# A change to a kernel

A Trainium2 kernel in Tile. Each change is traced through the code before it is run; then its result is given, and at the end why.

## The inputs

From the reference program:

~~~python
D_MODEL = 1024
BATCH = 1
SEQ = 256
DEPTH = 1
DEC_BATCH = 1
DEC_SEQ = 2048
PAST_LEN = 128
GRID_W = 64
HEAD_DIM = 64
EPS = 1e-6
NA_HEADS = 4
NA_WIN_ROWS = 8
NA_WIN_COLS = 16
NA_QCOLS = 16
NA_KCOLS = 32
S5_WIDTH = 256
S5_GROUP = 16
S5_GROUPS = S5_WIDTH // S5_GROUP
S5_STATE = 64
S5_DT_MIN = 1e-3
S5_DT_MAX = 1e-1
GQA_Q_HEADS = 4
GQA_KV_HEADS = 2
GQA_BLOCK = 128
ROPE_THETA = 10000.0
ROPE_AXIS_DIM = HEAD_DIM // 2
HGRN_HEADS = 4
HGRN_DK = 64
HGRN_DV = 64
HGRN_CHUNK = 64
MEM_TOKENS = 256
XA_HEADS = 4
XA_HEAD_DIM = 64
XA_W = XA_HEADS * XA_HEAD_DIM
D_FF = 2816
CONV_W = 3
NA_W = NA_HEADS * HEAD_DIM
GQA_W = GQA_Q_HEADS * HEAD_DIM
GQA_KV_W = GQA_KV_HEADS * HEAD_DIM
HGRN_KW = HGRN_HEADS * HGRN_DK
HGRN_W = HGRN_HEADS * HGRN_DV
MIX_W = NA_W + S5_WIDTH + GQA_W + HGRN_W
IN_SPLITS = (NA_W, NA_W, NA_W, S5_WIDTH, GQA_W, GQA_KV_W, GQA_KV_W, HGRN_KW, HGRN_KW, HGRN_KW, HGRN_W, HGRN_W)
IN_W = sum(IN_SPLITS)
~~~

The reference program's inputs, by name, type and shape:

~~~text
x_prompt: float32 [1, 256, 1024]
x_sample: float32 [1, 2048, 1024]
mem_prompt: float32 [1, 256, 1024]
mem_sample: float32 [1, 256, 1024]
norm_mix_w: float32 [1, 1024]
w_in: float32 [1, 1024, 2816]
na_rpb: float32 [1, 4, 15, 31]
s5_lambda_re: float32 [1, 2, 16, 64]
s5_lambda_im: float32 [1, 2, 16, 64]
s5_log_dt: float32 [1, 2, 16]
s5_b_re: float32 [1, 2, 16, 64, 16]
s5_b_im: float32 [1, 2, 16, 64, 16]
s5_c_re: float32 [1, 2, 16, 16, 64]
s5_c_im: float32 [1, 2, 16, 16, 64]
s5_d: float32 [1, 256]
s5_glu_w: float32 [1, 256, 256]
s5_glu_b: float32 [1, 256]
gqa_q_norm_w: float32 [1, 64]
gqa_k_norm_w: float32 [1, 64]
hgrn_lower_bound: float32 [1, 256]
mix_out_norm_w: float32 [1, 1024]
w_out: float32 [1, 1024, 1024]
norm_xattn_w: float32 [1, 1024]
norm_mem_w: float32 [1, 1024]
xattn_w_q: float32 [1, 1024, 256]
xattn_w_kv: float32 [1, 1024, 512]
xattn_w_o: float32 [1, 256, 1024]
norm_ffn_w: float32 [1, 1024]
ffn_w_up: float32 [1, 1024, 5632]
ffn_conv_w: float32 [1, 3, 2816]
ffn_conv_b: float32 [1, 2816]
ffn_w_down: float32 [1, 2816, 1024]
final_norm_w: float32 [1024]
~~~

## The kernel

This version passes the check below. Parts that the changes do not touch are left out, as marked.

~~~python
import math
from contextlib import ExitStack
import numpy as np
import concourse.bacc as bacc
import concourse.bass as bass
import concourse.tile as tile
from concourse import mybir
from concourse.bass_utils import run_bass_kernel_spmd
from concourse.masks import make_identity
F32 = mybir.dt.float32
F32R = mybir.dt.float32r
I32 = mybir.dt.int32
# ... lines 13 to 16 left out
PSUM = bass.MemoryType.PSUM
DRAM = bass.MemoryType.DRAM
P = 128
T_S, T_P = 2048, 256
T = T_S + T_P
NB = T // P
D = 1024
KD = D // P
EPS = 1e-6
TG = 384
NTG = T // TG
BPG = TG // P
C_QA, C_KA, C_VA, C_UB, C_QC, C_KC, C_VC, C_QD, C_ZF, C_ZB, C_VD, C_GD = (
    0, 256, 512, 768, 1024, 1280, 1408, 1536, 1792, 2048, 2304, 2560)
W_ORDER = [("kv", C_KC), ("qc", C_QC), ("zf", C_ZF), ("zb", C_ZB), ("gd", C_GD),
           ("ub", C_UB), ("qd", C_QD), ("vd", C_VD), ("qa", C_QA), ("ka", C_KA), ("va", C_VA)]
NG = len(W_ORDER)
N_PRE = 5
D_FF = 2816
NF = D_FF // P
MEM = 512
# ... lines 38 to 40 left out
def f32(ap):
    return ap.bitcast(F32)
class K:
    def __init__(self, tc, io, ctx):
        self.tc = tc
        self.nc = tc.nc
        self.io = io
        self.const = ctx.enter_context(tc.tile_pool(name="const", bufs=1))
        self.dram = ctx.enter_context(tc.tile_pool(name="dram", bufs=1, space=DRAM))
        nc = self.nc
        self.ident = self.const.tile([P, P], F32, name="ident")
        make_identity(nc, self.ident)
        d = self.dram
        self.s = {}
        for n, shape in (
            ("qaT", [2, P, T]), ("kaT", [2, P, T]), ("va", [T, 256]),
            ("ub", [2, P, 8, 2, T // 16]),
            ("qT", [2, P, T]), ("ff", [2, P, T]), ("kf", [2, P, T]), ("fb", [2, P, T]), ("kb", [2, P, T]),
            ("vd", [T, 256]), ("sg", [T, 256]),
            ("qr", [T, 256]), ("kr", [T, 128]), ("vc", [T, 128]),
            ("mix", [T, D]), ("x2", [T, D]),
        ):
            self.s[n] = d.tile(shape, F32, name="s_" + n)
        self.hT = [[d.tile([P, KD, TG], F32, name=f"s_h{i}_{g}") for g in range(NTG)] for i in range(2)]
    def rsqrt(self, pool, v, n, tag):
# ... lines 66 to 74 left out
        for _ in range(3):
            nc.vector.tensor_tensor(out=t, in0=y, in1=y, op=ALU.mult)
            nc.vector.tensor_tensor(out=t, in0=t, in1=h, op=ALU.mult)
            nc.vector.scalar_tensor_tensor(out=y, in0=t, scalar=1.5, in1=y, op0=ALU.add, op1=ALU.mult)
        return y
    def split_weights(self, raw, hi, lo, cols, eng_lo):
        nc = self.nc
        for c in range(0, cols, 1024):
            w = min(1024, cols - c)
            nc.scalar.activation(out=hi[:, c:c + w], in_=raw[:, c:c + w], func=AF.Copy)
            eng_lo.tensor_tensor(out=lo[:, c:c + w], in0=raw[:, c:c + w], in1=f32(hi)[:, c:c + w],
                                 op=ALU.subtract)
    def mm3(self, out, lh, ll, rh, rl, first, last):
        mm = self.nc.tensor.matmul
# ... lines 89 to 94 stand in the diff
    sl = slice(col0, col0 + n)
    for c in range(KD):
        pt = psum.tile([P, n], F32, tag="tr", name="tr")
        for b, x in enumerate(xs):
            nc.tensor.transpose(pt[:, b * P:(b + 1) * P], x[:, c * P:(c + 1) * P], k.ident)
        nc.scalar.activation(out=hi[:, c, sl], in_=pt, func=AF.Copy, scale=w_sb[:, c:c + 1])
        nc.vector.scalar_tensor_tensor(out=lo[:, c, sl], in0=pt, scalar=w_sb[:, c:c + 1],
                                       in1=f32(hi)[:, c, sl], op0=ALU.mult, op1=ALU.subtract)
def rms_scale(k, xs, outs, xp, small, tag):
    nc = k.nc
    nb = len(xs)
# ... lines 106 to 113 left out
def load_split(k, wp, io_ap, bufs=2):
    nc = k.nc
    raw = wp.tile([P, KD, 256], F32, tag="raw", name="raw", bufs=1)
    nc.sync.dma_start(out=raw, in_=io_ap)
    wh = wp.tile([P, KD, 256], F32R, tag="wh", name="wh", bufs=bufs)
    wl = wp.tile([P, KD, 256], F32R, tag="wl", name="wl", bufs=bufs)
    fl = "p a b -> p (a b)"
    k.split_weights(raw.rearrange(fl), wh.rearrange(fl), wl.rearrange(fl), KD * 256, nc.gpsimd)
    return wh, wl
def stage_pre(k):
    nc, tc, io, s = k.nc, k.tc, k.io, k.s
    with ExitStack() as ctx:
        cp = ctx.enter_context(tc.tile_pool(name="a_c", bufs=1))
        wp = ctx.enter_context(tc.tile_pool(name="a_w", bufs=1))
        hp = ctx.enter_context(tc.tile_pool(name="a_h", bufs=2))
        xp = ctx.enter_context(tc.tile_pool(name="a_x", bufs=5))
        op = ctx.enter_context(tc.tile_pool(name="a_o", bufs=3))
        sm = ctx.enter_context(tc.tile_pool(name="a_s", bufs=2))
        pst = ctx.enter_context(tc.tile_pool(name="a_pt", bufs=2, space=PSUM))
        psm = ctx.enter_context(tc.tile_pool(name="a_pm", bufs=6, space=PSUM))
        w_sb = cp.tile([P, KD], F32, name="a_nw")
        nc.sync.dma_start(out=w_sb, in_=io["norm_mix"])
        qw = cp.tile([P, 64], F32, name="a_qw")
        nc.sync.dma_start(out=qw, in_=io["qn_w"])
        kw = cp.tile([P, 64], F32, name="a_kw")
        nc.sync.dma_start(out=kw, in_=io["kn_w"])
        cs = cp.tile([P, NB, 2, 32], F32, name="a_cs")
        nc.sync.dma_start(out=cs, in_=io["rope"])
        ws = None
        for tg in range(NTG):
            xs = []
            for b in range(BPG):
                xt = xp.tile([P, D], F32, tag="x", name="x")
                nc.sync.dma_start(out=xt, in_=io["x"][(tg * BPG + b) * P:(tg * BPG + b + 1) * P, :])
                xs.append(xt)
            if ws is None:
                ws = [load_split(k, wp, io["w_in"][j], bufs=N_PRE) for j in range(N_PRE)]
            hi = hp.tile([P, KD, TG], F32R, tag="hhi", name="hhi")
            lo = hp.tile([P, KD, TG], F32R, tag="hlo", name="hlo")
            rms_scale(k, xs, xs, xp, sm, "a")
            transpose_split(k, xs, hi, lo, w_sb, pst)
# ... lines 155 to 184 stand in the diff
    for m in range(2):
        ps = psm.tile([P, TG], F32, tag="mm", name="mm")
# ... lines 187 to 192 stand in the diff
                                  ps.rearrange("p (k h j) -> p k h j", h=2, j=8))
            nc.sync.dma_start(out=s["ub"][m, :, :, :, tg * (TG // 16):(tg + 1) * (TG // 16)], in_=ut)
            continue
        if nm in ("zf", "zb"):
            for sc, dst in ((1.0, "f"), (-1.0, "k")):
                o = op.tile([P, TG], F32, tag="o", name="o")
                nc.scalar.activation(out=o, in_=ps, func=AF.Sigmoid, scale=sc)
                nc.sync.dma_start(out=s[dst + nm[1]][m, :, tsl], in_=o)
            continue
        o = op.tile([P, TG], F32, tag="o", name="o")
        if nm == "qa":
            nc.vector.tensor_scalar(out=o, in0=ps, scalar1=0.125, scalar2=None, op0=ALU.mult)
        else:
            nc.vector.tensor_copy(o, ps)
        nc.sync.dma_start(out=s[{"qa": "qaT", "ka": "kaT", "qd": "qT"}[nm]][m, :, tsl], in_=o)
def in_proj_tm(k, nm, tg, hi, lo, wh, wl, op, sm, psm, qw, kw, cs):
    nc, s = k.nc, k.s
    o = op.tile([P, BPG, 256], F32, tag="ot", name="ot")
    for b in range(BPG):
        ps = psm.tile([P, 256], F32, tag="mm", name="mm")
# ... lines 213 to 218 stand in the diff
            nc.vector.tensor_tensor(out=o[:, b, :], in0=ps, in1=sig, op=ALU.mult)
        else:
            nc.vector.tensor_copy(o[:, b, :], ps)
    t0 = tg * TG
    def rows(t, c0=0, c1=256):
        return s[t][t0:t0 + TG, c0:c1].rearrange("(b p) c -> p b c", p=P)
    if nm in ("va", "vd", "gd"):
        nc.sync.dma_start(out=rows("sg" if nm == "gd" else nm), in_=o)
        return
    nh = 4 if nm == "qc" else 2
    if nm == "kv":
        nc.sync.dma_start(out=rows("vc", 0, 128), in_=o[:, :, 128:256])
    x = o[:, :, :nh * 64].rearrange("p b (h e) -> p b h e", e=64)
    w = qw if nm == "qc" else kw
    sq = op.tile([P, BPG, nh, 64], F32, tag="t1" + nm, name="sq", bufs=1)
    nc.scalar.activation(out=sq, in_=x, func=AF.Square)
    ss = sm.tile([P, BPG, nh], F32, tag="ss" + nm, name="ss")
# ... lines 236 to 238 left out
    r = k.rsqrt(sm, ssf, BPG * nh, "r" + nm).rearrange("p (b h) -> p b h", b=BPG)
    nc.vector.tensor_tensor(out=x, in0=x, in1=r.unsqueeze(3).to_broadcast([P, BPG, nh, 64]), op=ALU.mult)
    nc.gpsimd.tensor_tensor(out=x, in0=x, in1=w.unsqueeze(1).unsqueeze(1).to_broadcast([P, BPG, nh, 64]),
                            op=ALU.mult)
    tb = tg * BPG
    cos = cs[:, tb:tb + BPG, 0, :]
    sin = cs[:, tb:tb + BPG, 1, :]
    t1 = op.tile([P, BPG, nh, 2, 32], F32, tag="t1" + nm, name="t1", bufs=1)
    t2 = op.tile([P, BPG, nh, 2, 32], F32, tag="t2" + nm, name="t2", bufs=1)
    xh = x.rearrange("p b h (f e) -> p b h f e", f=2)
    for f in range(2):
        nc.vector.tensor_tensor(out=t1[:, :, :, f, :], in0=xh[:, :, :, f, :],
                                in1=cos.unsqueeze(2).to_broadcast([P, BPG, nh, 32]), op=ALU.mult)
        nc.gpsimd.tensor_tensor(out=t2[:, :, :, f, :], in0=xh[:, :, :, 1 - f, :],
                                in1=sin.unsqueeze(2).to_broadcast([P, BPG, nh, 32]), op=ALU.mult)
# ... lines 254 to 256 left out
    nc.sync.dma_start(out=rows("qr" if nm == "qc" else "kr", 0, nh * 64),
                      in_=t1.rearrange("p b h f e -> p b (h f e)"))
def na_rows():
    out = []
    for base, rows in ((0, T_S // GRID), (T_S // GRID, T_P // GRID)):
        win = min(8, rows)
        for r in range(rows):
            r0 = min(max(r - win // 2, 0), rows - win)
            out.append((base + r, base + r0, win, r0 - r + 7))
    return out
def stage_na(k, ctx, side=None):
    nc, tc, io, s = k.nc, k.tc, k.io, k.s
    NR = T // GRID
    ip = ctx.enter_context(tc.tile_pool(name="na_i", bufs=1, side=side))
    qp = ctx.enter_context(tc.tile_pool(name="na_q", bufs=2, side=side))
    wp = ctx.enter_context(tc.tile_pool(name="na_w", bufs=3, side=side))
    sm = ctx.enter_context(tc.tile_pool(name="na_s", bufs=4, side=side))
    ps_s = ctx.enter_context(tc.tile_pool(name="na_ps", bufs=2, space=PSUM, side=side))
    ps_t = ctx.enter_context(tc.tile_pool(name="na_pt", bufs=2, space=PSUM, side=side))
    ps_o = ctx.enter_context(tc.tile_pool(name="na_po", bufs=1, space=PSUM, side=side))
# ... lines 277 to 281 left out
    for hp in range(2):
        kt = ip.tile([P, T], F32, tag="kt", name="kt")
        nc.sync.dma_start(out=kt, in_=s["kaT"][hp])
        bt = ip.tile([P, 15, 64], F32, tag="bt", name="bt")
        nc.sync.dma_start(out=bt, in_=io["na_bias"][hp])
        cols = slice(P * hp, P * hp + P)
        ve = ip.tile([P, NB, P], F32, tag="ve", name="ve")
        nc.sync.dma_start(out=ve, in_=s["va"][:, cols].rearrange("(b p) c -> p b c", p=P))
        vo = ip.tile([P, NB - 1, P], F32, tag="vo", name="vo")
        nc.sync.dma_start(out=vo, in_=s["va"][64:T - 64, cols].rearrange("(b p) c -> p b c", p=P))
        rows = na_rows()
        for r4 in range(0, NR, 4):
            bd = bds[turn % 3]
            turn += 1
            for hs in (UP, DN):
                nc.sync.dma_start(out=bd[hs, :, hs], in_=s["qaT"][hp, hs, r4 * 64:r4 * 64 + 256]
# ... lines 298 to 301 left out
            for j in range(4):
                r, r0, win, dr0 = rows[r4 + j]
                n = win * 64
                ps = ps_s.tile([P, 512], F32, tag="s", name="s")
# ... lines 306 to 308 left out
                mx = sm.tile([P, 1], F32, tag="mx", name="mx")
                nc.vector.tensor_tensor_reduce(
                    sb[:, :n], bt[:, dr0:dr0 + win, :].rearrange("p a b -> p (a b)"), ps[:, :n],
                    scale=1.0, scalar=-3e38, op0=ALU.add, op1=ALU.max, accum_out=mx)
                nm = sm.tile([P, 1], F32, tag="nm", name="nm")
                nc.vector.tensor_scalar(out=nm, in0=mx, scalar1=-1.0, scalar2=None, op0=ALU.mult)
                pe = wp.tile([P, 512], F32, tag="pe", name="pe")
                nc.scalar.activation(out=pe[:, :n], in_=sb[:, :n], func=AF.Exp, bias=nm,
                                     accum_out=sums[:, j:j + 1])
                pt = ps_t.tile([P, 4, P], F32, tag="pt", name="pt")
                nt = n // P
                for i in range(nt):
                    nc.tensor.transpose(pt[:, i, :], pe[:, i * P:(i + 1) * P], k.ident)
                pT = wp.tile([P, 4, P], F32, tag="pT", name="pT")
                if j % 2 == 0:
                    nc.scalar.activation(out=pT[:, :nt], in_=pt[:, :nt], func=AF.Copy)
                else:
                    nc.vector.tensor_copy(pT[:, :nt], pt[:, :nt])
# ... lines 327 to 330 left out
            rs = sm.tile([P, 4], F32, tag="rs", name="rs")
            nc.vector.reciprocal(out=rs, in_=sums)
            for h in range(2):
                hs = slice(64 * h, 64 * h + 64)
                nc.vector.tensor_tensor(out=oa[hs], in0=po[hs, :, hs],
                                        in1=rs[hs, :].unsqueeze(2).to_broadcast([64, 4, 64]), op=ALU.mult)
            for h, hs in enumerate((UP, DN)):
                c0 = 128 * hp + 64 * h
                nc.sync.dma_start(out=s["mix"][r4 * 64:r4 * 64 + 256, c0:c0 + 64]
                                  .rearrange("(r q) c -> q r c", q=64), in_=oa[hs])
def stage_hgrn(k, ctx, side=None):
    nc, tc, io, s = k.nc, k.tc, k.io, k.s
    cp = ctx.enter_context(tc.tile_pool(name="hg_c", bufs=1, side=side))
    pp = ctx.enter_context(tc.tile_pool(name="hg_p", bufs=1, side=side))
    lp = ctx.enter_context(tc.tile_pool(name="hg_l", bufs=2, side=side))
    wp = ctx.enter_context(tc.tile_pool(name="hg_w", bufs=2, side=side))
    ps_a = ctx.enter_context(tc.tile_pool(name="hg_pa", bufs=2, space=PSUM, side=side))
    ps_b = ctx.enter_context(tc.tile_pool(name="hg_pb", bufs=1, space=PSUM, side=side))
    masks = cp.tile([P, 7, P], U32, name="hg_m")
    nc.sync.dma_start(out=masks, in_=io["hg_mask"])
    kz = [[cp.tile([P, TG], F32, name=f"kz{i}_{h}") for h in range(2)] for i in range(3)]
# ... lines 352 to 354 left out
    for hp in range(2):
        hgrn_pair(k, hp, masks, kz, pp, lp, wp, ps_a, ps_b)
def hgrn_pair(k, hp, masks, kz, pp, lp, wp, ps_a, ps_b):
    nc, s = k.nc, k.s
    cols = slice(P * hp, P * hp + P)
# ... lines 360 to 362 left out
    kv = pp.tile([P, 2, NB, 64], F32, tag="kvs", name="kvs")
# ... lines 364 to 370 left out
    for g in range(NTG):
        tsl = slice(g * TG, (g + 1) * TG)
        ld = {}
        for n, src in (("q", "qT"), ("f1", "ff"), ("k1", "kf"), ("f0", "fb"), ("k0", "kb")):
            ld[n] = lp.tile([P, TG], F32, tag="ld" + n, name="ld" + n)
            nc.sync.dma_start(out=ld[n], in_=s[src][hp, :, tsl])
# ... lines 377 to 381 left out
        qqs.append(qq)
        atts.append(att)
        kd = kz[turn[0] % 3]
        turn[0] += 1
        for h, hs in enumerate(heads):
# ... lines 387 to 394 left out
        while m <= 64:
# ... lines 396 to 398 left out
            ks = kz[turn[0] % 3]
            turn[0] += 1
            for h, hs in enumerate(heads):
                nc.scalar.activation(out=halves(ks[h][hs])[:, :, 0, :], in_=halves(kk[1][hs])[:, :, 0, :], func=AF.Copy)
                nc.scalar.activation(out=halves(ks[h][hs])[:, :, 1, :], in_=halves(kk[0][hs])[:, :, 1, :], func=AF.Copy)
            pa = ps_a.tile([P, 2, 4, P], F32, tag="pa", name="pa")
            def mixed(b):
                base = qq[:, 0, b * P:b * P + P]
                return bass.AP(tensor=base.tensor, offset=base.offset,
                               ap=[list(base.ap[0]), [2 * m, P // (2 * m)], [TG + m, 2], [1, m]])
# ... lines 409 to 431 left out
        for d in range(2):
            pt = ps_b.tile([P, BPG, P], F32, tag="pb", name="pt")
# ... lines 434 to 442 left out
    first, last = (0, T_S // P), (T_S // P - 1, NB - 1)
# ... lines 444 to 450 left out
    for g in range(NTG):
        sd = wp.tile([P, 2, BPG, P], F32, tag="sd", name="sd")
        nc.gpsimd.memset(sd, 0.0)
        c0, c1 = g * BPG, (g + 1) * BPG
# ... lines 455 to 492 left out
NK = T // 16
NKS = T_S // 16
def s5_tables(k, tp, bp):
    nc, io = k.nc, k.io
    V = nc.vector
    def t(name, shape=(P, G5)):
        return tp.tile(list(shape), F32, name="s5_" + name)
# ... lines 500 to 544 left out
    sn, cs = t("sn"), t("cs")
# ... lines 546 to 554 left out
        ts(cs, cs, a, op0=ALU.add)
# ... lines 556 to 592 left out
    V.reciprocal(out=den, in_=den)
    are, aim = asc[0][:, 1, :], asc[1][:, 1, :]
    ts(nre, are, -1.0, op0=ALU.add)
    cr, ci = t("cr"), t("ci")
# ... lines 597 to 627 left out
    while m < NKS:
        cmul(V, [a[:, :, m:2 * m] for a in rot], [a[:, :, 0:m] for a in rot],
             [x.unsqueeze(2).to_broadcast([P, G5, m]) for x in w], [x[:, :, :m] for x in rtm])
# ... lines 631 to 639 left out
def stage_s5(k, ctx, side=None):
# ... lines 641 to 643 left out
    tp = ctx.enter_context(tc.tile_pool(name="s5_t", bufs=1, side=side))
    bp = ctx.enter_context(tc.tile_pool(name="s5_b", bufs=1, side=side))
    b2 = ctx.enter_context(tc.tile_pool(name="s5_b2", bufs=2, side=side))
    psp = ctx.enter_context(tc.tile_pool(name="s5_ps", bufs=3, space=PSUM, side=side))
# ... lines 648 to 650 left out
def s5_batch(k, gb, tb, kts, bp, b2, psp):
# ... lines 652 to 665 left out
    cv = [tb["craw"][:, i, gs, :].unsqueeze(2).to_broadcast([P, n, 18, 16]) for i in range(2)]
    pv = [a[:, gs, :].unsqueeze(3).to_broadcast([P, n, 18, 16]) for a in tb["pc"]]
# ... lines 668 to 671 left out
    bv = [a[:, gs, 0:16].unsqueeze(3).to_broadcast([P, n, 16, 8]) for a in tb["bb"]]
    tg = [bp.tile([P, n, 16, 8], F32, tag=f"tmg{i}", name=f"bt{i}") for i in range(2)]
    for h in range(2):
        pv = [a[:, gs, 8 * h:8 * h + 8].unsqueeze(2).to_broadcast([P, n, 16, 8]) for a in tb["pb"]]
        cmul(G, [a[:, :, h] for a in ba], bv, pv, tg)
    kp = [psp.tile([P, 16, 16], F32, tag="ps", name="kp") for _ in range(2)]
# ... lines 678 to 690 left out
    for i in range(n):
        base = kts[gb, 32 * i:32 * i + 16, :]
        for z, m0 in enumerate((15, 23, 7)):
# ... lines 694 to 696 left out
    for i in range(n):
        pt = psp.tile([P, 2, 2, P], F32, tag="ps", name="pt")
        for h in range(2):
            for ri in range(2):
                nc.tensor.transpose(pt[:, h, ri, :], ba[ri][:, i, h].rearrange("p c j -> p (c j)"), k.ident)
        nc.scalar.activation(out=lb[:, i], in_=pt, func=AF.Copy)
    e = [b2.tile([P, n, NK], F32, tag=f"e{i}", name=f"e{i}") for i in range(2)]
    rho = bp.tile([P, n, NK], F32, tag="rho", name="rho")
    V.tensor_copy(rho, tb["rho"][:, gs].unsqueeze(2).to_broadcast([P, n, NK]))
# ... lines 706 to 710 left out
    px = [psp.tile([P, 2, 256], F32, tag="ps", name="px") for _ in range(2)]
# ... lines 712 to 736 left out
        py = psp.tile([P, 2, NK], F32, tag="ps", name="py")
# ... lines 738 to 748 left out
def stage_s5_glu(k, ctx, side=None):
    tc = k.tc
    gp = ctx.enter_context(tc.tile_pool(name="s5_g", bufs=1, side=side))
    g2 = ctx.enter_context(tc.tile_pool(name="s5_g2", bufs=2, side=side))
    psm = ctx.enter_context(tc.tile_pool(name="s5_pg", bufs=2, space=PSUM, side=side))
    pst = ctx.enter_context(tc.tile_pool(name="s5_pt", bufs=1, space=PSUM, side=side))
    s5_glu(k, k.yb, gp, g2, psm, pst)
def s5_glu(k, yb, gp, g2, psm, pst):
    nc, io, s = k.nc, k.io, k.s
# ... lines 758 to 764 left out
    for ct in range(2):
# ... lines 766 to 775 left out
        h.append(y)
    o = [gp.tile([P, T], F32, name=f"o{m}") for m in range(2)]
    for g in range(NTG):
        sl = slice(g * TG, (g + 1) * TG)
        for m in range(2):
            ps = psm.tile([P, TG], F32, tag="g", name="ps")
# ... lines 782 to 784 left out
            t = g2.tile([P, TG], F32, tag="tg", name="tg")
# ... lines 786 to 793 left out
    for q in range(18):
        pt = pst.tile([P, 256], F32, tag="t", name="pt")
        for m in range(2):
            if q < 16:
                c0 = (q % 8) * 2 * NK + (q // 8) * NK
                src = o[m][:, c0:c0 + P]
            else:
                src = cp[:, m, q - 16].rearrange("p j k -> p (j k)")
            nc.tensor.transpose(pt[:, m * P:(m + 1) * P], src, k.ident)
        dst = ot[:, q, :] if q < 16 else op_[:, q - 16, :]
        nc.scalar.activation(out=dst, in_=pt, func=AF.Copy, scale=0.25)
    nc.sync.dma_start(out=s["mix"][0:T_S, 256:512].rearrange("(k q) c -> k q c", q=16), in_=ot)
    for hh in range(2):
        nc.sync.dma_start(out=s["mix"][T_S:T, 256:512].rearrange("(k h j) c -> h j k c", h=2, j=8)[hh],
                          in_=op_[:, hh, :])
def stage_gqa(k, ctx, side=None):
    nc, tc = k.nc, k.tc
    pp = ctx.enter_context(tc.tile_pool(name="gq_p", bufs=1, side=side))
# ... lines 812 to 833 stand in the diff
    for dup in range(2):
        nc.sync.dma_start(out=x[:, :n, dup, :], in_=src[b0 * P:(b0 + n) * P, c0:c0 + 64]
                          .rearrange("(b p) c -> p b c", p=P))
    pt = ps_t.tile([P, 4, P], F32, tag="t", name="pt")
    for b in range(n):
        nc.tensor.transpose(pt[:, b, :], x[:, b].rearrange("p a c -> p (a c)"), k.ident)
    return pt.rearrange("p a b -> p (a b)")[:, :n * P]
def gqa_keys(k, kv, pools):
    nc, s = k.nc, k.s
    pp, wp, sm, ps_m, ps_s, ps_o, ps_t = pools
    va = pp.tile([P, NB, P], F32R, tag="va", name="va")
    vb = pp.tile([P, NB, P], F32R, tag="vb", name="vb")
    nc.gpsimd.memset(f32(va)[:, :, 64:128], 1.0)
    nc.gpsimd.memset(f32(vb)[:, :, 64:128], 0.0)
    ks = pp.tile([P, T], F32R, tag="ks", name="ks")
    ka = pp.tile([P, T], F32R, tag="ka", name="ka")
    nc.gpsimd.memset(f32(ka)[DN, :], 0.0)
# ... lines 851 to 856 stand in the diff
        nc.vector.tensor_tensor(out=ka[UP, sl], in0=pf[UP], in1=f32(ks)[UP, sl], op=ALU.subtract)
    for b0 in range(0, NB, 6):
        vr = wp.tile([P, 6, 64], F32, tag="vr", name="vr", bufs=1)
        nc.sync.dma_start(out=vr, in_=s["vc"][b0 * P:(b0 + 6) * P, 64 * kv:64 * kv + 64]
                          .rearrange("(b p) c -> p b c", p=P))
# ... lines 862 to 868 stand in the diff
    q0, nq, k0, nk = chunk
# ... lines 870 to 891 stand in the diff
        m1 = sm.tile([P, 4], F32, tag="m1", name="m1")
# ... lines 893 to 898 stand in the diff
                         start=True, stop=True)
    nc.scalar.activation(out=qa[DN, :nq], in_=pb.rearrange("p a b -> p (a b)")[DN, :nq], func=AF.Copy, scale=-1.0)
    yield qs, qa
def gqa_main(k, kv, keys, h, chunk, prep, pools):
    nc, s = k.nc, k.s
    pp, wp, sm, ps_m, ps_s, ps_o, ps_t = pools
    q0, nq, k0, nk = chunk
    ks, ka, va, vb = keys
# ... lines 907 to 913 stand in the diff
        nc.tensor.matmul(ps[:, :nq], lhsT=ka[:, ksl], rhs=qa[:, :nq], start=False, stop=True)
        pe = wp.tile([P, 512], F32, tag="pe", name="pe")
        nc.scalar.activation(out=pe[:, :nq], in_=ps[:, :nq], func=AF.Exp)
        ph = wp.tile([P, 512], F32R, tag="ph", name="ph")
        nc.vector.tensor_copy(ph[:, :nq], pe[:, :nq])
# ... lines 919 to 941 stand in the diff
        wp = ctx.enter_context(tc.tile_pool(name="m_w", bufs=1))
        kt = wp.tile([P, 2, MEM], F32, name="m_kt")
        vt = wp.tile([P, MEM // P, 256], F32, name="m_vt")
        with ExitStack() as c2:
            mid_memory(k, kt, vt, c2)
        wts = {}
        with ExitStack() as c2:
            rp = c2.enter_context(tc.tile_pool(name="m_r", bufs=3))
            for n, kt_, cols in (("w_out", KD, D), ("xq", KD, 256), ("xo", 2, D)):
                hi = wp.tile([P, kt_, cols], F32R, name="m_h" + n)
                lo = wp.tile([P, kt_, cols], F32R, name="m_l" + n)
                step = 1024 // cols
                for i in range(0, kt_, step):
# ... lines 955 to 957 left out
                    k.split_weights(raw.rearrange(fl), hi[:, i:i + step].rearrange(fl),
                                    lo[:, i:i + step].rearrange(fl), 1024, nc.gpsimd)
                wts[n] = (hi, lo)
# ... lines 961 to 964 left out
        hp = ctx.enter_context(tc.tile_pool(name="m_h", bufs=1))
        xp = ctx.enter_context(tc.tile_pool(name="m_x", bufs=4))
        ap = ctx.enter_context(tc.tile_pool(name="m_a", bufs=2))
        sm = ctx.enter_context(tc.tile_pool(name="m_s", bufs=2))
        ps_t = ctx.enter_context(tc.tile_pool(name="m_pt", bufs=2, space=PSUM))
        ps_m = ctx.enter_context(tc.tile_pool(name="m_pm", bufs=2, space=PSUM))
        ps_s = ctx.enter_context(tc.tile_pool(name="m_ps", bufs=2, space=PSUM))
        for g in range(NTG):
            mid_group(k, g, wts, mw, xw, kt, vt, hp, xp, ap, sm, ps_t, ps_m, ps_s)
def mid_memory(k, kt, vt, ctx):
    nc, tc, io = k.nc, k.tc, k.io
    xp = ctx.enter_context(tc.tile_pool(name="mm_x", bufs=4))
    sm = ctx.enter_context(tc.tile_pool(name="mm_s", bufs=1))
    ps = ctx.enter_context(tc.tile_pool(name="mm_p", bufs=3, space=PSUM))
# ... lines 979 to 984 left out
    for b in range(MEM // P):
        x = xp.tile([P, D], F32, tag="x", name="x")
        nc.sync.dma_start(out=x, in_=io["mem"][b * P:(b + 1) * P, :])
        xs.append(x)
    rms_scale(k, xs, xs, xp, sm, "mm")
    for c in range(KD):
        pt = ps.tile([P, MEM], F32, tag="t", name="pt")
        for b, x in enumerate(xs):
            nc.tensor.transpose(pt[:, b * P:(b + 1) * P], x[:, c * P:(c + 1) * P], k.ident)
        nc.scalar.activation(out=mt[:, c, :], in_=pt, func=AF.Copy, scale=w[:, c:c + 1])
# ... lines 995 to 1005 left out
def mid_group(k, g, wts, mw, xw, kt, vt, hp, xp, ap, sm, ps_t, ps_m, ps_s):
    nc, io, s = k.nc, k.io, k.s
# ... lines 1008 to 1011 left out
    for b in range(BPG):
        x = xp.tile([P, D], F32, tag="mx", name="mx", bufs=3)
        nc.sync.dma_start(out=x, in_=s["mix"][rows[b], :])
        gt = ap.tile([P, 256], F32, tag="sg", name="sg", bufs=3)
        nc.sync.dma_start(out=gt, in_=s["sg"][rows[b], :])
# ... lines 1017 to 1020 left out
        xs.append(x)
        sgs.append(gt)
# ... lines 1023 to 1033 left out
    hi = hp.tile([P, KD, TG], F32R, tag="hi", name="hi")
    lo = hp.tile([P, KD, TG], F32R, tag="lo", name="lo")
    transpose_split(k, xs, hi, lo, mw, ps_t)
    x1 = []
    wh, wl = wts["w_out"]
    for b in range(BPG):
# ... lines 1040 to 1042 left out
        for n in range(2):
            ns = slice(512 * n, 512 * n + 512)
            ps = ps_m.tile([P, 512], F32, tag="m", name="ps")
            for c in range(KD):
                k.mm3(ps, hi[:, c, bs], lo[:, c, bs], wh[:, c, ns], wl[:, c, ns], c == 0, c == KD - 1)
            V.tensor_tensor(out=x[:, ns], in0=x[:, ns], in1=ps, op=ALU.add)
        x1.append(x)
    xn = [xp.tile([P, D], F32, tag="mx", name="xn", bufs=3) for _ in range(BPG)]
    rms_scale(k, x1, xn, xp, sm, "m1")
    hi = hp.tile([P, KD, TG], F32R, tag="hi", name="hi")
    lo = hp.tile([P, KD, TG], F32R, tag="lo", name="lo")
    transpose_split(k, xn, hi, lo, xw, ps_t)
    qt = ap.tile([P, 2, TG], F32, tag="qt", name="qt")
    wh, wl = wts["xq"]
    for m in range(2):
        ps = ps_m.tile([P, TG], F32, tag="m", name="ps")
        ms = slice(m * P, (m + 1) * P)
        for c in range(KD):
            k.mm3(ps, wh[:, c, ms], wl[:, c, ms], hi[:, c, :], lo[:, c, :], c == 0, c == KD - 1)
# ... lines 1062 to 1065 left out
    for m in range(2):
        pT = ap.tile([P, 2, 2, TG], F32, tag="pT", name="pT")
        for b in range(BPG):
            m0 = 0 if (g * BPG + b) * P < T_S else 256
            ps = ps_s.tile([P, 2, 512], F32, tag="s", name="ps")
            for h, hs in enumerate(heads):
                nc.tensor.matmul(ps[:, h, :256], lhsT=qt[hs, m, b * P:(b + 1) * P], rhs=kt[hs, m, m0:m0 + 256],
                                 start=True, stop=True)
            mx = sm.tile([P, 2], F32, tag="mx", name="mx")
            V.tensor_reduce(out=mx, in_=ps[:, :, :256], axis=AX.X, op=ALU.max)
            V.tensor_scalar(out=mx, in0=mx, scalar1=-1.0, scalar2=None, op0=ALU.mult)
            pe = ap.tile([P, 2, 256], F32, tag="pe", name="pe")
            su = sm.tile([P, 2], F32, tag="su", name="su")
            for h in range(2):
                nc.scalar.activation(out=pe[:, h, :], in_=ps[:, h, :256], func=AF.Exp, bias=mx[:, h:h + 1],
                                     accum_out=su[:, h:h + 1])
            V.reciprocal(out=su, in_=su)
# ... lines 1083 to 1085 left out
            pt = ps_t.tile([P, 2, 2, P], F32, tag="tr", name="pt")
            for h in range(2):
                for i in range(2):
                    nc.tensor.transpose(pt[:, h, i, :], pe[:, h, i * P:(i + 1) * P], k.ident)
            V.tensor_copy(pT[:, :, :, b * P:(b + 1) * P], pt)
        po = ps_m.tile([P, TG], F32, tag="m", name="po")
        b0 = 0
        while b0 < BPG:
            samp = (g * BPG + b0) * P < T_S
            b1 = b0
            while b1 < BPG and ((g * BPG + b1) * P < T_S) == samp:
                b1 += 1
            vb = 0 if samp else 2
            for h, hs in enumerate(heads):
                for i in range(2):
                    c0 = 128 * m + 64 * h
                    nc.tensor.matmul(po[hs, b0 * P:b1 * P], lhsT=vt[:, vb + i, c0:c0 + 64],
# ... lines 1103 to 1106 left out
    wh, wl = wts["xo"]
    for b in range(BPG):
        bs = slice(b * P, (b + 1) * P)
        for n in range(2):
            ns = slice(512 * n, 512 * n + 512)
            ps = ps_m.tile([P, 512], F32, tag="m", name="ps")
            for c in range(2):
                k.mm3(ps, oh[:, c, bs], ol[:, c, bs], wh[:, c, ns], wl[:, c, ns], c == 0, c == 1)
            V.tensor_tensor(out=x1[b][:, ns], in0=x1[b][:, ns], in1=ps, op=ALU.add)
        nc.sync.dma_start(out=s["x2"][rows[b], :], in_=x1[b])
SG = 768
# ... lines 1118 to 1120 left out
def stage_ffn(k):
    nc, tc, io = k.nc, k.tc, k.io
    with ExitStack() as ctx:
        cp = ctx.enter_context(tc.tile_pool(name="f_c", bufs=1))
        hp = ctx.enter_context(tc.tile_pool(name="f_h", bufs=1))
        xp = ctx.enter_context(tc.tile_pool(name="f_x", bufs=3))
        wp = ctx.enter_context(tc.tile_pool(name="f_w", bufs=3))
        up = ctx.enter_context(tc.tile_pool(name="f_u", bufs=6))
        ep = ctx.enter_context(tc.tile_pool(name="f_e", bufs=2))
        sm = ctx.enter_context(tc.tile_pool(name="f_s", bufs=1))
        ps_t = ctx.enter_context(tc.tile_pool(name="f_pt", bufs=1, space=PSUM))
        ps_u = ctx.enter_context(tc.tile_pool(name="f_pu", bufs=2, space=PSUM))
        ps_d = ctx.enter_context(tc.tile_pool(name="f_pd", bufs=3, space=PSUM))
# ... lines 1134 to 1141 left out
        for sg in range(NSG):
            ffn_group(k, sg, fw, cw, yw, edge, hp, xp, wp, up, ep, sm, ps_t, ps_u, ps_d)
def ffn_weights(k, wp, src, tag, bufs):
# ... lines 1145 to 1147 left out
    hi = wp.tile([P, 1024], F32R, tag=tag + "h", name=tag + "h", bufs=bufs)
    lo = wp.tile([P, 1024], F32R, tag=tag + "l", name=tag + "l", bufs=bufs)
    k.split_weights(raw, hi, lo, 1024, nc.gpsimd)
    return hi, lo
def ffn_group(k, sg, fw, cw, yw, edge, hp, xp, wp, up, ep, sm, ps_t, ps_u, ps_d):
    nc, io, s = k.nc, k.io, k.s
    V = nc.vector
    t0, t1 = sg * SG, sg * SG + SG
    hi = hp.tile([P, KD, SG + 2], F32R, tag="hi", name="hi")
    lo = hp.tile([P, KD, SG + 2], F32R, tag="lo", name="lo")
# ... lines 1158 to 1160 left out
    for c0 in (0, 4):
        pt = ps_t.tile([P, 4, P], F32, tag="tr", name="pt")
        for c in range(4):
            nc.tensor.transpose(pt[:, c, :], edge[:, (c0 + c) * P:(c0 + c + 1) * P], k.ident)
        for c in range(4):
            for i, col in ((0, 0), (1, SG + 1)):
                o = slice(col, col + 1)
                w = fw[:, c0 + c:c0 + c + 1]
                nc.scalar.activation(out=hi[:, c0 + c, o], in_=pt[:, c, i:i + 1], func=AF.Copy, scale=w)
                V.scalar_tensor_tensor(out=lo[:, c0 + c, o], in0=pt[:, c, i:i + 1], scalar=w,
                                       in1=f32(hi)[:, c0 + c, o], op0=ALU.mult, op1=ALU.subtract)
    for cond, col in ((sg == 0, 0), (sg == NSG - 1, SG + 1)):
        if cond:
            nc.gpsimd.memset(f32(hi)[:, :, col:col + 1], 0.0)
            nc.gpsimd.memset(f32(lo)[:, :, col:col + 1], 0.0)
    for g in range(SG // TG):
        xs = []
        for b in range(BPG):
# ... lines 1179 to 1181 left out
            xs.append(x)
        rms_scale(k, xs, xs, xp, sm, "fx")
        transpose_split(k, xs, hi, lo, fw, ps_t, col0=1 + g * TG)
    acc = hp.tile([P, BSG, D], F32, tag="acc", name="acc")
    nc.sync.dma_start(out=acc, in_=s["x2"][t0:t1, :].rearrange("(b p) c -> p b c", p=P))
    def up_part(f):
# ... lines 1188 to 1191 left out
        for c in range(SG // TG):
            q0 = c * TG
            pg = ps_u.tile([P, TG + 2], F32, tag="pg", name="pg")
            pa = ps_u.tile([P, TG], F32, tag="pa", name="pa")
            for j in range(KD):
                ws = slice(j * P, (j + 1) * P)
                k.mm3(pg, wg[0][:, ws], wg[1][:, ws], hi[:, j, q0:q0 + TG + 2], lo[:, j, q0:q0 + TG + 2],
                      j == 0, j == KD - 1)
            for j in range(KD):
                ws = slice(j * P, (j + 1) * P)
                k.mm3(pa, wa[0][:, ws], wa[1][:, ws], hi[:, j, q0 + 1:q0 + 1 + TG], lo[:, j, q0 + 1:q0 + 1 + TG],
# ... lines 1203 to 1206 left out
            cut = T_S - (t0 + q0)
            cut = cut if 0 < cut < TG else None
            for tap, off in ((0, 0), (2, 2)):
                if cut is None:
# ... lines 1211 to 1220 left out
            cs = slice(q0, q0 + TG)
            nc.scalar.activation(out=uh[:, cs], in_=gc, func=AF.Copy)
            nc.gpsimd.tensor_tensor(out=ul[:, cs], in0=gc, in1=f32(uh)[:, cs], op=ALU.subtract)
        return uh, ul
    def down_part(fs, us):
        ws = [ffn_weights(k, wp, io["w_down"][f], "d", 4) for f in fs]
        for b in range(BSG):
            bs = slice(b * P, (b + 1) * P)
            for n in range(2):
                ns = slice(512 * n, 512 * n + 512)
                pd = ps_d.tile([P, 512], F32, tag="pd", name="pd")
                for i in range(len(fs)):
                    k.mm3(pd, us[i][0][:, bs], us[i][1][:, bs], ws[i][0][:, ns], ws[i][1][:, ns],
# ... lines 1234 to 1237 left out
    for n in PARTS:
        fs = list(range(f0, f0 + n))
# ... lines 1240 to 1246 left out
    for b in range(BSG):
        junk = xp.tile([P, D], F32, tag="junk", name="junk", bufs=1)
        nc.scalar.activation(out=junk, in_=acc[:, b, :], func=AF.Square, accum_out=ss[:, b:b + 1])
    V.tensor_scalar(out=ss, in0=ss, scalar1=1.0 / D, scalar2=EPS, op0=ALU.mult, op1=ALU.add)
    r = k.rsqrt(sm, ss, BSG, "fy")
    for b in range(BSG):
        V.scalar_tensor_tensor(out=acc[:, b, :], in0=acc[:, b, :], scalar=r[:, b:b + 1], in1=yw, op0=ALU.mult,
                               op1=ALU.mult)
        nc.sync.dma_start(out=io["out"][t0 + b * P:t0 + b * P + P, :], in_=acc[:, b, :])
def build(tc, io):
    with ExitStack() as ctx:
# ... lines 1258 to 1265 stand in the diff
        stage_s5(k, c5, "right")
        stage_hgrn(k, ch, "left")
        c5.close()
        cl, cn = ExitStack(), ExitStack()
        stage_s5_glu(k, cl, "right")
        ch.close()
        stage_na(k, cn, "left")
        cl.close()
        cn.close()
        stage_mid(k)
        stage_ffn(k)
def host_layout(inp):
    a = {n: np.asarray(v) for n, v in inp.items()}
    io = {}
# ... lines 1280 to 1283 left out
    w_in = a["w_in"][0].reshape(KD, P, -1)
    io["w_in"] = np.stack([w_in[:, :, c:c + 256].transpose(1, 0, 2) for _, c in W_ORDER])
# ... lines 1286 to 1293 left out
    q, kc = np.arange(64)[:, None], np.arange(64)[None, :]
    c0 = np.clip(q - 8, 0, 48)
    inw = (kc >= c0) & (kc < c0 + 16)
    bias = a["na_rpb"][0][:, :, np.clip(kc - q, -15, 15) + 15]
# ... lines 1298 to 1320 left out
        io[n] = feat(a[src][0])
# ... lines 1322 to 1324 left out
        io[n] = rows(a[src][0])
# ... lines 1326 to 1334 left out
    io = {n: nc.dram_tensor("in_" + n, v.shape, mybir.dt.from_np(v.dtype), kind="ExternalInput").ap()
          for n, v in arrays.items()}
# ... lines 1337 to 1342 left out
~~~

## The check

Each version is built for the chip and then run in the instruction-level simulator with its race detector on. The run must end, and the outputs must be finite and agree with the reference within bounds. A version can fail by a data race, a semaphore race, a deadlock, NaN or inf, wrong values, a read of memory that it has not written, or a refusal by the build. The simulator fills memory that was never written with NaN and refuses most reads of bytes that still belong to an earlier tile. Tile gives a tile its slot at its first write; tiles of one tag take their slots in the order in which the code first writes them, while other ready work may be reordered; a deadlock over slots is found when the kernel is built.

## Change 1, to the kernel above

~~~diff
--- before.py
+++ after.py
@@ -89,6 +89,16 @@
         mm(out, lhsT=lh, rhs=rh, start=first, stop=False)
         mm(out, lhsT=lh, rhs=rl, start=False, stop=False)
         mm(out, lhsT=ll, rhs=rh, start=False, stop=last)
+def weave(main, filler):
+    owed = 0.0
+    for want in main:
+        owed += want
+        while owed > 0:
+            got = next(filler, None)
+            if got is None:
+                owed = -1e18
+            else:
+                owed -= got
 def transpose_split(k, xs, hi, lo, w_sb, psum, col0=0):
     nc = k.nc
     n = len(xs) * P
@@ -155,30 +165,35 @@
             nc.sync.dma_start(out=k.hT[0][tg], in_=f32(hi))
             nc.sync.dma_start(out=k.hT[1][tg], in_=f32(lo))
             for j in range(N_PRE):
-                in_proj(k, W_ORDER[j][0], tg, hi, lo, *ws[j], op, sm, psm, qw, kw, cs)
+                for _ in in_proj(k, W_ORDER[j][0], tg, hi, lo, *ws[j], op, sm, psm, qw, kw, cs):
+                    pass
 def in_proj(k, nm, tg, hi, lo, wh, wl, op, sm, psm, qw=None, kw=None, cs=None):
     if nm in ("qa", "ka", "ub", "qd", "zf", "zb"):
-        in_proj_fm(k, nm, tg, hi, lo, wh, wl, op, psm)
-    else:
-        in_proj_tm(k, nm, tg, hi, lo, wh, wl, op, sm, psm, qw, kw, cs)
+        return in_proj_fm(k, nm, tg, hi, lo, wh, wl, op, psm)
+    return in_proj_tm(k, nm, tg, hi, lo, wh, wl, op, sm, psm, qw, kw, cs)
 def stage_rest(k, ctx, side=None):
     nc, tc, io = k.nc, k.tc, k.io
     wp = ctx.enter_context(tc.tile_pool(name="r_w", bufs=2, side=side))
     hp = ctx.enter_context(tc.tile_pool(name="r_h", bufs=2, side=side))
     op = ctx.enter_context(tc.tile_pool(name="r_o", bufs=3, side=side))
     psm = ctx.enter_context(tc.tile_pool(name="r_pm", bufs=2, space=PSUM, side=side))
-    for sg in range(3):
-        hts = []
-        for tg in (2 * sg, 2 * sg + 1):
-            hi = hp.tile([P, KD, TG], F32R, tag="hhi", name="hhi")
-            lo = hp.tile([P, KD, TG], F32R, tag="hlo", name="hlo")
-            nc.sync.dma_start(out=f32(hi), in_=k.hT[0][tg])
-            nc.sync.dma_start(out=f32(lo), in_=k.hT[1][tg])
-            hts.append((tg, hi, lo))
-        for j in range(N_PRE, NG):
-            w = load_split(k, wp, io["w_in"][j])
+    def steps():
+        units = [(sg, j) for sg in range(3) for j in range(N_PRE, NG)]
+        w = load_split(k, wp, io["w_in"][N_PRE])
+        for i, (sg, j) in enumerate(units):
+            if j == N_PRE:
+                hts = []
+                for tg in (2 * sg, 2 * sg + 1):
+                    hi = hp.tile([P, KD, TG], F32R, tag="hhi", name="hhi")
+                    lo = hp.tile([P, KD, TG], F32R, tag="hlo", name="hlo")
+                    nc.sync.dma_start(out=f32(hi), in_=k.hT[0][tg])
+                    nc.sync.dma_start(out=f32(lo), in_=k.hT[1][tg])
+                    hts.append((tg, hi, lo))
+            nw = load_split(k, wp, io["w_in"][units[i + 1][1]]) if i + 1 < len(units) else None
             for tg, hi, lo in hts:
-                in_proj(k, W_ORDER[j][0], tg, hi, lo, *w, op, None, psm)
+                yield from in_proj(k, W_ORDER[j][0], tg, hi, lo, *w, op, None, psm)
+            w = nw
+    return steps()
 def in_proj_fm(k, nm, tg, hi, lo, wh, wl, op, psm):
     nc, s = k.nc, k.s
     tsl = slice(tg * TG, (tg + 1) * TG)
@@ -187,6 +202,9 @@
         for c in range(KD):
             w = slice(m * P, (m + 1) * P)
             k.mm3(ps, wh[:, c, w], wl[:, c, w], hi[:, c, :], lo[:, c, :], c == 0, c == KD - 1)
+            if c < KD - 1:
+                yield 480
+        yield 480
         if nm == "ub":
             ut = op.tile([P, 8, 2, TG // 16], F32, tag="o", name="ut")
             nc.vector.tensor_copy(ut.rearrange("p j h k -> p k h j"),
@@ -213,6 +231,7 @@
         bs = slice(b * P, (b + 1) * P)
         for c in range(KD):
             k.mm3(ps, hi[:, c, bs], lo[:, c, bs], wh[:, c, :], wl[:, c, :], c == 0, c == KD - 1)
+            yield 325
         if nm == "gd":
             sig = op.tile([P, 256], F32, tag="sig", name="sig")
             nc.scalar.activation(out=sig, in_=ps, func=AF.Sigmoid)
@@ -812,22 +831,41 @@
     wp = ctx.enter_context(tc.tile_pool(name="gq_w", bufs=3, side=side))
     sm = ctx.enter_context(tc.tile_pool(name="gq_s", bufs=2, side=side))
     ps_m = ctx.enter_context(tc.tile_pool(name="gq_pm", bufs=1, space=PSUM, side=side))
-    ps_s = ctx.enter_context(tc.tile_pool(name="gq_ps", bufs=2, space=PSUM, side=side))
+    ps_s = ctx.enter_context(tc.tile_pool(name="gq_ps", bufs=3, space=PSUM, side=side))
     ps_o = ctx.enter_context(tc.tile_pool(name="gq_po", bufs=1, space=PSUM, side=side))
     ps_t = ctx.enter_context(tc.tile_pool(name="gq_pt", bufs=1, space=PSUM, side=side))
     pools = (pp, wp, sm, ps_m, ps_s, ps_o, ps_t)
     chunks = [(c, 512, 0, T_S) for c in range(0, T_S, 512)] + [(T_S, T_P, T_S, T_P)]
-    for kv in range(2):
-        keys = gqa_keys(k, kv, pools)
-        units = [(h, ch) for h in range(2) for ch in chunks]
-        prep = list(gqa_prep(k, kv, keys, *units[0], pools))
-        for i, (h, ch) in enumerate(units):
-            nxt = gqa_prep(k, kv, keys, *units[i + 1], pools) if i + 1 < len(units) else iter(())
-            got = []
-            for _ in gqa_main(k, kv, keys, h, ch, prep[-1], pools):
-                got += [x for _, x in zip(range(1), nxt)]
-            got += list(nxt)
-            prep = got
+    def steps():
+        for kv in range(2):
+            keys = []
+            for x in gqa_keys(k, kv, pools):
+                keys = x or keys
+                yield 2000
+            units = [(h, ch) for h in range(2) for ch in chunks]
+            ready = []
+            for u in units[:2]:
+                for x in gqa_prep(k, kv, keys, *u, pools):
+                    if x:
+                        ready.append(x)
+                    yield 500
+            late = iter(())
+            for i, (h, ch) in enumerate(units):
+                nxt = gqa_prep(k, kv, keys, *units[i + 2], pools) if i + 2 < len(units) else iter(())
+                main = gqa_main(k, kv, keys, h, ch, ready.pop(0), pools)
+                for j, last in enumerate(main):
+                    if last:
+                        late = last
+                        break
+                    ready += [x for x in (next(nxt, None), next(nxt, None) if j % 4 == 3 else None) if x]
+                    if j >= 2:
+                        next(late, None)
+                    yield FILL
+                ready += [x for x in nxt if x]
+            for _ in late:
+                yield 500
+    return steps()
+FILL = 700
 def gqa_load_t(k, src, c0, b0, n, wp, ps_t):
     nc = k.nc
     x = wp.tile([P, 4, 2, 64], F32, tag="x", name="x", bufs=2)
@@ -851,6 +889,7 @@
     nc.gpsimd.memset(f32(ka)[64:65, :], 1.0)
     for b0 in range(0, NB, 4):
         n = min(4, NB - b0)
+        yield None
         pf = gqa_load_t(k, s["kr"], 64 * kv, b0, n, wp, ps_t)
         sl = slice(b0 * P, (b0 + n) * P)
         nc.scalar.activation(out=ks[:, sl], in_=pf, func=AF.Copy)
@@ -862,7 +901,7 @@
         nc.vector.tensor_copy(va[:, b0:b0 + 6, 0:64], vr)
         nc.vector.tensor_tensor(out=vb[:, b0:b0 + 6, 0:64], in0=vr, in1=f32(va)[:, b0:b0 + 6, 0:64],
                                 op=ALU.subtract)
-    return ks, ka, va, vb
+    yield ks, ka, va, vb
 def gqa_prep(k, kv, keys, h, chunk, pools):
     nc, s = k.nc, k.s
     pp, wp, sm, ps_m, ps_s, ps_o, ps_t = pools
@@ -870,22 +909,20 @@
     ks = keys[0]
     nqb = nq // P
     pf = gqa_load_t(k, s["qr"], 128 * kv + 64 * h, q0 // P, nqb, wp, ps_t)
-    qs = wp.tile([P, 512], F32R, tag="qs", name="qs", bufs=2)
-    qa = wp.tile([P, 512], F32R, tag="qa", name="qa", bufs=2)
+    qs = wp.tile([P, 512], F32R, tag="qs", name="qs")
+    qa = wp.tile([P, 512], F32R, tag="qa", name="qa")
     nc.scalar.activation(out=qs[:, :nq], in_=pf, func=AF.Copy, scale=0.125)
     nc.vector.scalar_tensor_tensor(out=qs[DN, :nq], in0=pf[DN], scalar=0.125, in1=f32(qs)[DN, :nq],
                                    op0=ALU.mult, op1=ALU.subtract)
     nc.scalar.activation(out=qa[UP, :nq], in_=pf[UP], func=AF.Copy, scale=0.125)
     yield None
-    half = min(1024, nk)
-    mx = sm.tile([P, 4, 2], F32, tag="mx", name="mx")
+    half = min(512, nk)
+    mx = sm.tile([P, 4, 4], F32, tag="mx", name="mx")
     for qb in range(nqb):
         for i, kc in enumerate(range(k0, k0 + nk, half)):
-            pm = ps_m.tile([P, 1024], F32, tag="m", name="pm")
-            for j in range(0, half, 512):
-                w = min(512, half - j)
-                nc.tensor.matmul(pm[:, j:j + w], lhsT=qs[:, qb * P:qb * P + P], rhs=ks[:, kc + j:kc + j + w],
-                                 start=True, stop=True)
+            pm = ps_m.tile([P, 512], F32, tag="m", name="pm")
+            nc.tensor.matmul(pm[:, :half], lhsT=qs[:, qb * P:qb * P + P], rhs=ks[:, kc:kc + half],
+                             start=True, stop=True)
             nc.vector.tensor_reduce(out=mx[:, qb, i:i + 1], in_=pm[:, :half], axis=AX.X, op=ALU.max)
             yield None
     if nk > half:
@@ -893,6 +930,7 @@
         nc.vector.tensor_reduce(out=m1[:, :nqb], in_=mx[:, :nqb], axis=AX.X, op=ALU.max)
     else:
         m1 = mx[:, :, 0]
+    yield None
     pb = ps_t.tile([P, 4, P], F32, tag="t", name="pb")
     for qb in range(nqb):
         nc.tensor.matmul(pb[DN, qb, :], lhsT=m1[:, qb:qb + 1].to_broadcast([P, 64]), rhs=k.ident,
@@ -907,7 +945,7 @@
     qs, qa = prep
     nqb, nkb = nq // P, nk // P
     po = ps_o.tile([P, 512], F32, tag="o", name="po")
-    for kb in range(nkb):
+    def scores(kb):
         ksl = slice(k0 + kb * P, k0 + kb * P + P)
         ps = ps_s.tile([P, 512], F32, tag="s", name="ps")
         nc.tensor.matmul(ps[:, :nq], lhsT=ks[:, ksl], rhs=qs[:, :nq], start=True, stop=False)
@@ -919,23 +957,32 @@
         pl = wp.tile([P, 512], F32R, tag="pl", name="pl")
         eng = nc.gpsimd if kb % 2 else nc.vector
         eng.tensor_tensor(out=pl[:, :nq], in0=pe[:, :nq], in1=f32(ph)[:, :nq], op=ALU.subtract)
+        return ph, pl
+    ahead = [scores(0), scores(1)]
+    for kb in range(nkb):
+        if kb + 2 < nkb:
+            ahead.append(scores(kb + 2))
+        yield None
+        ph, pl = ahead.pop(0)
         vt = (k0 + kb * P) // P
         nc.tensor.matmul(po[:, :nq], lhsT=va[:, vt, :], rhs=ph[:, :nq], start=kb == 0, stop=False)
         nc.tensor.matmul(po[:, :nq], lhsT=vb[:, vt, :], rhs=ph[:, :nq], start=False, stop=False)
         nc.tensor.matmul(po[:, :nq], lhsT=va[:, vt, :], rhs=pl[:, :nq], start=False, stop=kb == nkb - 1)
-        yield
     ou = wp.tile([P, 512], F32, tag="ou", name="ou", bufs=1)
     nc.scalar.activation(out=ou[:, :nq], in_=po[:, :nq], func=AF.Copy)
-    pt = ps_t.tile([P, 4, P], F32, tag="t", name="pt")
-    for qb in range(nqb):
-        nc.tensor.transpose(pt[:, qb, :], ou[:, qb * P:(qb + 1) * P], k.ident)
-    rs = sm.tile([P, 4], F32, tag="rs", name="rs")
-    nc.vector.reciprocal(out=rs[:, :nqb], in_=pt[:, :nqb, 64])
-    oc = wp.tile([P, 4, 64], F32, tag="oc", name="oc", bufs=2)
-    nc.vector.tensor_tensor(out=oc[:, :nqb], in0=pt[:, :nqb, 0:64],
-                            in1=rs[:, :nqb].unsqueeze(2).to_broadcast([P, nqb, 64]), op=ALU.mult)
-    c0 = 512 + 128 * kv + 64 * h
-    nc.sync.dma_start(out=s["mix"][q0:q0 + nq, c0:c0 + 64].rearrange("(b p) c -> p b c", p=P), in_=oc[:, :nqb])
+    def finish():
+        pt = ps_t.tile([P, 4, P], F32, tag="t", name="pt")
+        for qb in range(nqb):
+            nc.tensor.transpose(pt[:, qb, :], ou[:, qb * P:(qb + 1) * P], k.ident)
+        rs = sm.tile([P, 4], F32, tag="rs", name="rs")
+        nc.vector.reciprocal(out=rs[:, :nqb], in_=pt[:, :nqb, 64])
+        oc = wp.tile([P, 4, 64], F32, tag="oc", name="oc", bufs=2)
+        nc.vector.tensor_tensor(out=oc[:, :nqb], in0=pt[:, :nqb, 0:64],
+                                in1=rs[:, :nqb].unsqueeze(2).to_broadcast([P, nqb, 64]), op=ALU.mult)
+        c0 = 512 + 128 * kv + 64 * h
+        nc.sync.dma_start(out=s["mix"][q0:q0 + nq, c0:c0 + 64].rearrange("(b p) c -> p b c", p=P), in_=oc[:, :nqb])
+        yield None
+    yield finish()
 def stage_mid(k):
     nc, tc, io = k.nc, k.tc, k.io
     with ExitStack() as ctx:
@@ -1258,8 +1305,12 @@
         k = K(tc, io, ctx)
         stage_pre(k)
         cg, cr = ExitStack(), ExitStack()
-        stage_gqa(k, cg, "left")
-        stage_rest(k, cr, "right")
+        g = stage_gqa(k, cg, "left")
+        r = stage_rest(k, cr, "right")
+        with tc.manual_schedule(engines={mybir.EngineType.PE}):
+            weave(g, r)
+            for _ in r:
+                pass
         cg.close()
         cr.close()
         c5, ch = ExitStack(), ExitStack()
~~~

### Trace

1. Hunks in order.
 - `weave` is new: it advances a main generator and pays off a time debt with a filler generator.
 - `in_proj` now returns a generator. `stage_pre` drains it, and `stage_rest` returns `steps()`, which loads one weight set ahead (tags `raw`, `wh`, `wl`).
 - `in_proj_fm` and `in_proj_tm` gain yields.
 - `stage_gqa` takes `gq_ps` from 2 to 3 banks, returns `steps()`, prepares two units ahead and delays the tail of each unit in `late`.
 - `gqa_keys` becomes a generator.
 - `gqa_prep` gives `qs`/`qa` three slots, shrinks `pm` to 512 columns and widens `mx` to [P,4,4].
 - `gqa_main` runs scores two blocks ahead and moves the output tail into `finish()`.
 - `build` weaves both stages with PE in manual order.

2. PSUM. Before: `pm` took 2 banks, `gq_ps` 2, `gq_po` 1, `gq_pt` 1, `r_pm` 2, which is 8. Now `pm` [P,512] F32 is 2048 bytes, one bank, and `gq_ps` is 3: 1+3+1+1+2 = 8. It fits exactly. Each matmul output stays within one bank.

3. SBUF. `qs` and `qa` each gain one 2 KiB slot, 4 KiB together. A sum of the printed tags of both stages gives about 104 KB for the right side and about 77 KB for the left, plus constants, well below the 208 KiB the Trainium skill (SBUF page) calls usable. This closes.

4. Does `weave` end? Main yields 2000, 500 or `FILL` = 700, filler yields 480 or 325. When the filler runs dry `owed` becomes -1e18 and the `while` stays false while main goes on. When main ends first, `for _ in r: pass` drains the rest. `FILL` is a module name bound before `build` runs. Both generators are consumed fully.

5. `stage_rest` slots with PE fixed. Unit 0 holds `w`, and `nw` takes slot two of `wh`/`wl`. Unit 1 loads the third set into unit 0's slot, and every matmul on that set was emitted earlier. At i = 6, `j == N_PRE` again (6 values, 5 to 10): the new `hhi`/`hlo` tiles take slots whose readers all precede. At i = 17 `nw` is None and is not used. `psm` has two slots, and each evacuation is emitted before the next tile but one. No cycle is visible.

6. Score look-ahead. For nkb = 16: `ahead` holds 0 and 1; at kb = 0 block 2 is added, then block 0 is popped and multiplied. Block 3 is written after PV(0). At most three `ph`/`pl` are live against `bufs=3`, and three `ps` against three banks. At kb = 13 block 15 is appended; at kb = 14 and 15 nothing is added. For nkb = 2, `scores(0)` and `scores(1)` cover both blocks. PE in program order can always proceed.

7. `qs`/`qa`: during unit i the live tiles are those of i, i+1 and the one being prepared for i+2, three against three slots (`wp` has bufs=3). `nxt` is drained by `ready += [x for x in nxt if x]` before the next unit, so `ready.pop(0)` receives the right pair in order.

8. `ps_t` has one slot, shared by the load transposes, `pb` and the `pt` of `finish`. The load's three readers come before the first `yield None`; `pb` has its reader before `yield qs, qa`; `finish` emits its readers without a yield in between. No two of these tiles need to be open together, so PE order gives no slot cycle.

9. Maxima. nk = 2048: half = 512, i runs 0..3, all four columns of `mx` are written, and `nk > half` reduces them to `m1`. nk = 256: half = 256, only column 0 is written and only `mx[:, :, 0]` is read, for nqb = 2. No unwritten column is read. Interleaved accumulation groups (`po`, `ps`, `mm`) lie in different banks, so the zero region of one start, which the Trainium skill (PSUM page) puts at one bank per quadrant, does not touch another.

10. `keys = x or keys` keeps the tuple from the last yield of `gqa_keys`. For kv = 1, `va`, `vb`, `ks`, `ka` reuse single slots after all kv = 0 matmuls have been emitted. Fine.

11. Is every `finish()` run? A main yields None nkb times, then `yield finish()`. In `stage_gqa` the deferred tail of the previous unit runs only through `if j >= 2: next(late, None)`, which stands after `if last: late = last; break`. Unit 0 (nkb = 16): `late` is `iter(())`; at j = 16 `late` becomes finish of unit 0. Unit 1: j = 0 and 1 skip, j = 2 runs finish of unit 0 to its yield, with all its instructions emitted; later calls return None. Units 2 and 3 run likewise, so after unit 3 `late` is finish of unit 3, not started.

12. Unit 4 is `(0, (2048, 256, 2048, 256))`, nkb = 2. j = 0: last is None, `j >= 2` false. j = 1: None, false. j = 2: `last` is the finish generator, so `late = last` and `break`. The finish of unit 3 is overwritten without one `next`. A generator that is never advanced emits nothing: no transposes, no reciprocal, no DMA. `for _ in late` after the loop sees only unit 9's tail. Unit 4's own tail does run, at j = 2 of unit 5.

13. The same happens at unit 9: the finish of unit 8 is lost. Per kv, two stores are missing: q0 = 1536, nq = 512, `c0 = 512 + 128*kv + 64*h` for h = 0 and 1. Thus `mix[1536:2048, 512:768]` has no writer from this stage. Could another stage write there? The printed stores of NA go to columns 0..255 and of S5 to 256..511; the printed GQA store is the only one for 512..767. HGRN's store is left out, but its width of 256 leaves columns 768..1023 for it.

14. Reader: `mid_group` does `nc.sync.dma_start(out=x, in_=s["mix"][rows[b], :])` over all 1024 columns. For g = 4 and 5 the blocks 12 to 15 take in those rows. `s_mix` is a DRAM scratch tile with no other initialiser printed, so these bytes were never written and hold the NaN fill. The other effect, an `ou` tile without readers, only frees its single slot early and cannot hang.

15. Weighing: the slot counts, banks and PE order close, so no build deadlock is expected. The lost tails are fixed by Python control flow and hold on every schedule. The first thing met at run time should be the load of never-written rows of `mix` in the middle stage. If that load is let through, NaN spreads through the projection into the output, which makes E the next candidate. The forecast is a read of unwritten memory.

Verdict before the run: it reads memory that it has not written, or goes out of bounds (chance of passing: 3 in 100).

### Result

The version produced NaN or inf.

~~~text
NonfiniteError: s_mix_79 has 32768 nan elements, 25%
~~~

## Trying a fix

Steps 12 and 13 found this fault. The 32768 NaN elements of `s_mix_79` are one 128-row block times columns 512 to 767, 25% of 128 x 1024. Each `finish()` must be advanced before the next unit's `ou` write; `j >= 1` does that for `nkb` = 2.

~~~diff
--- before.py
+++ after.py
@@ -859,5 +859,5 @@
                         break
                     ready += [x for x in (next(nxt, None), next(nxt, None) if j % 4 == 3 else None) if x]
-                    if j >= 2:
+                    if j >= 1:
                         next(late, None)
                     yield FILL
~~~

Units 4 and 9 now advance the previous tail at j = 1, before their own `ou` is written into the single slot, so all ten stores per `kv` are emitted. Slot counts (`bufs`) and banks do not change. `pt` enters the single `gq_pt` slot only between closed uses. The remaining risk is a second fault in the fixed PE order or in a later stage that the NaN hid; it looks small. Chance of passing: 89 in 100.

The patched version passed the check.

The run confirms that the lost stores were the fault and that the build accepts the earlier drain; the patched version was not run on a chip. The patch cures the fault. "Each `finish()` must be advanced before the next unit's `ou` write" is too strict: emitting needs it only before `late = last`, where a drain of `late` would also emit the tail. In every unit of 16 blocks that has a previous tail, the change's delay shrinks by one block; in units 4 and 9 the previous tail was not emitted at all before the patch.

## Why change 1 failed

A Python generator emits nothing until it is advanced, so `yield finish()` only hands the tail over, and rebinding `late` discards a tail that was never started. Before the change `gqa_main` emitted the transposes, the division and the store itself, after its block loop, so a unit of any length wrote its rows.

On a chip the code likewise never stores these attention results, so the middle stage would compute from whatever the scratch held: real harm.

The trace in hindsight. The forecast had the cause right but named another kind of failure than the one reported: step 12 decided the cause and step 13 found the second lost unit; both hold. Step 15 put a refused read of unwritten memory first and expected NaN only if the load were let through, and the report came as NaN. Step 13 placed HGRN in columns 768..1023 although its store is left out; the 25% agrees with that. The patched version clears the doubts about slots and PE order; it was not run on a chip.

To carry over. When a unit's tail becomes a generator that a later unit must advance, run the shortest unit by hand (here nkb = 2 against `j >= 2`) and check that the old generator is drained before its name is rebound.
